# A change to a kernel

A Trainium2 kernel in raw Bass. Each change is traced through the code before it is run; then its result is given, and at the end why.

## The inputs

From the reference program:

~~~python
D_MODEL = 1024
BATCH = 1
SEQ = 256
DEPTH = 2
N_EVEN = (DEPTH + 1) // 2
N_ODD = DEPTH // 2
HEAD_DIM = 64
CONV_W = 3
A_W = D_MODEL // 2
B_W = D_MODEL - A_W
POOL_WINDOWS = (2, 4, 8, 16)
N_POOL = len(POOL_WINDOWS)
POOL_G = B_W // N_POOL
EV_IN_W = 3 * A_W + B_W
MIX_W = A_W + B_W
H_FOX = D_MODEL // (2 * HEAD_DIM)
H_MOBA = D_MODEL // (2 * HEAD_DIM)
H_ATT = H_FOX + H_MOBA
ATT_W = H_ATT * HEAD_DIM
OD_IN_W = 3 * ATT_W + H_FOX
ATTN_SCALE = HEAD_DIM ** -0.5
FOX_Q_BLOCK = 128
MOBA_BLOCK = 256
MOBA_TOPK = 3
MOBA_Q_CHUNK = 32
T5_BUCKETS = 32
T5_MAX_DIST = 128
FORGET_BIAS_INIT = 2.0
D_FF = 2816
RMS_EPS = 1e-6
DEPTH_2 = 1
N_SB_HEADS = 8
N_DIFF_HEADS = 4
N_DIFF_MAPS = 2 * N_DIFF_HEADS
SB_WIDTH = N_SB_HEADS * HEAD_DIM
DIFF_V_DIM = 2 * HEAD_DIM
DIFF_WIDTH = N_DIFF_HEADS * DIFF_V_DIM
DIFF_QK_WIDTH = N_DIFF_MAPS * HEAD_DIM
MIX_WIDTH = SB_WIDTH + DIFF_WIDTH
IN_PROJ_WIDTH = 3 * SB_WIDTH + 2 * DIFF_QK_WIDTH + DIFF_WIDTH
CONV_WIDTH = 3
PLE_DIM = 256
def setup_inputs(seed=0):
    out = dict(first_inputs(seed))
    for name, value in second_inputs(seed + 1).items():
        if name != "x":
            out[name + "_2"] = value
    return out
def setup_inputs(seed=0):
    import zlib
    import numpy as np
    out = dict(_drawn_inputs(seed))
    spreads = {}
    factors = {'ffn_conv_b': 5.917,
     'lambda_q1_2': 6.802,
     'lambda_k1_2': 5.757,
     'lambda_q2_2': 171.904,
     'g_subln_2': 2.678,
     'conv_b_2': 4.535,
     'g_ple_2': 24.791,
     'lambda_k2_2': 64.0}
    for name, (base, spread) in spreads.items():
        noise = np.random.default_rng([zlib.crc32(name.encode()), seed]).standard_normal(out[name].shape)
        drawn = base * np.exp(spread * noise) if base else spread * noise
        out[name] = jnp.asarray(drawn.astype(out[name].dtype))
    for name, factor in factors.items():
        out[name] = (out[name] * factor).astype(out[name].dtype)
    return out
~~~

## The kernel

This version passes the check below. Parts that the changes do not touch are left out, as marked.

~~~python
import math
from contextlib import ExitStack
import concourse.bass as bass
import numpy as np
from concourse import mybir
P = 128
SEQ = 256
D = 1024
DC = D // P
FF = 2816
FC = FF // P
HALF = FC // 2
HD = 64
HEADS = 8
PAIRS = 8
PLE = 256 // P
RING = 4
SLOT = HALF * P
SPAN = 3 * P
TAPS = 3
EPS = 1e-6
NEG = -1e30
BUCKETS = 32
TABLE = 512
ROWS = 2 * HEADS + 1
POOLS = 4
POOL_OUT = 3
WARM_UP = 22
SUBLN_KEEP = 1.0 - (0.8 - 0.6 * math.exp(0.0))
LAMBDA_INIT = 0.8 - 0.6 * math.exp(0.0)
PHASES = [("even_in", 4, DC), ("even_out", 2, DC), ("up0", 11, DC), ("down0", 4, HALF),
          ("qkv0", 6, DC), ("out0", 2, DC), ("up1", 11, DC), ("down1", 4, HALF),
          ("qkv1", 6, DC), ("out1", 2, DC), ("up2", 11, DC), ("down2", 4, HALF),
          ("ple", 2, DC + PLE)]
POOL_SLOTS = {name: (0, 2) for name, _, _ in PHASES} | {"up2": (0, 2, 3)}
VECTORS = [("mix0", DC), ("ffn0", DC), ("mix1", DC), ("ffn1", DC), ("attn2", DC), ("ffn2", DC),
           ("ple", DC), ("final", DC), ("even_taps", TAPS * 4), ("pool_scale", POOLS),
           ("taps0", TAPS * FC), ("bias0", FC), ("taps1", TAPS * FC), ("bias1", FC),
           ("taps2", TAPS * 2 * FC), ("bias2", 2 * FC), ("subln", 1), ("lambdas", 4), ("gate_bias", 1), ("mid", DC)]
MID = 4
COLUMN, VECTOR_COLUMNS = {}, 0
for _name, _n in VECTORS:
    COLUMN[_name] = VECTOR_COLUMNS
    VECTOR_COLUMNS += _n
def build_program(nc, streams, x_in, p_in, vectors_in, pool_in, gate_in, rel_in, onehot_in, count_in, out):
    f32, f32r = mybir.dt.float32, mybir.dt.float32r
    ALU, ACT, AX = mybir.AluOpType, mybir.ActivationFunctionType, mybir.AxisListType
    ds = bass.ds
    base, total = {}, 0
    for name, quads, _ in PHASES:
        base[name] = total
        total += quads
    follow = {PHASES[n][0]: PHASES[n + 1] for n in range(len(PHASES) - 1)}
    quads_of = {name: quads for name, quads, _ in PHASES}
    tiles_of = {name: tiles for name, _, tiles in PHASES}
    ys_base, n = {}, 0
    for name, chunks in (("even_in", 8), ("up0", FC), ("att0", PAIRS), ("up1", FC), ("att1", PAIRS), ("up2", FC)):
        ys_base[name] = n
        n += chunks
# ... lines 60 to 62 left out
    def before(n, *which):
        return sum(k in which for k in kinds[:n])
    def soft_before(n):
        return before(n, "moba", "fox", "diff")
    def stick_before(n):
        return before(n, "stick")
    def ahead(name, i, s):
        if isinstance(i, int) and i == quads_of[name] - 1:
            return (follow[name][0], base[follow[name][0]]) if name in follow else (None, None)
        return name, i + (base[name] + 1)
    EARLY_UNITS = 3
    early_units = [(base[name] + 1, s) for name in ("out0", "out1") for s in range(EARLY_UNITS)]
    def is_early(name, i, s):
        return isinstance(i, int) and (base[name] + i + 1, s) in early_units
    def final_unit(name, i, s):
        return isinstance(i, int) and i == quads_of[name] - 1 and s == RING - 1
    table_dram = nc.dram_tensor("table_dram", (ROWS, TABLE), f32, kind="Internal").ap()
    toeplitz_dram = nc.dram_tensor("toeplitz_dram", (ROWS, P, SEQ), f32, kind="Internal").ap()
    with ExitStack() as ctx:
        def sb(name, shape, dt=f32):
            return ctx.enter_context(nc.sbuf_tensor(name, shape, dt))
        def sem(name):
            return ctx.enter_context(nc.semaphore(name))
# ... lines 86 to 88 left out
        ps = sb("ps", [P, PLE, 2, SEQ], f32r)
        raw = sb("raw", [P, RING, SLOT])
        wh = sb("wh", [P, RING, SLOT], f32r)
        wl = sb("wl", [P, RING, SLOT], f32r)
        qkv = sb("qkv", [P, 3 * DC, SEQ])
        bias = sb("bias", [P, HEADS + 1, SEQ])
# ... lines 95 to 116 left out
        PAD = 16
# ... lines 118 to 124 left out
        def slot(n, a, b):
            return work[:, n, a:b]
        def two(n, width):
            return work[:, n, 0:2 * width].rearrange("p (c t) -> p c t", c=2)
        def halves(n):
            return work[:, n, :].rearrange("p (c t) -> p c t", c=2)
# ... lines 131 to 151 left out
        psum = ctx.enter_context(nc.psum_tensor("psum", [P, 8, 512], f32))
        proj, aux = psum[:, 0:RING, :], psum[:, RING:2 * RING, :]
        QKV_BANKS = 3
# ... lines 155 to 159 left out
        EARLY = QKV_BANKS
        def qkv_bank(u):
            return turned_banks[:, 0, 0:SEQ] if u == EARLY else psum[:, u % QKV_BANKS, 0:SEQ]
# ... lines 163 to 217 left out
        turned_read = sem("turned_read")
        relu_done = sem("relu_done")
        log1p_done = sem("log1p_done")
        soft_done = sem("soft_done")
        stick_done = sem("stick_done")
        diff_copied = sem("diff_copied")
        diff_sum = sem("diff_sum")
        diff_mean = sem("diff_mean")
        diff_guess = sem("diff_guess")
        diff_y = sem("diff_y")
        ple_in = sem("ple_in")
        ple_gate = sem("ple_gate")
        h_final = sem("h_final")
        gained = sem("gained")
        last_scale = sem("last_scale")
        out_ready = sem("out_ready")
        pool_out_ready = sem("pool_out_ready")
        stored = sem("stored")
        flat_ys = ys[:, :, :, :].rearrange("p c a t -> p (c a t)")
        def split_weights(q, s, width):
            if isinstance(q, int) and (q, s) in early_units:
                at = PAIRS * 2 * SEQ + s * 2 * width
                return flat_ys[:, at:at + width], flat_ys[:, at + width:at + 2 * width]
            return wh[:, s, 0:width], wl[:, s, 0:width]
        def unit_bank(name, i, s):
            if name == "out1" and isinstance(i, int) and i == 0 and s == RING - 1:
                return spare_bank
            return proj[:, s:s + 1, 0:SEQ]
        def column(name, m):
            if isinstance(m, int):
                return vec[:, COLUMN[name] + m:COLUMN[name] + m + 1]
            return vec[:, ds(m + COLUMN[name], 1)]
        def each_quad(engine, first, end, body, steps=None, per_quad=0):
            if end - first < 2:
                for i in range(first, end):
                    body(i)
                return
            begun = steps.n if steps else 0
            with engine.Fori(first, end) as i:
                if steps:
                    steps.base, steps.n = (i - first) * per_quad + begun, 0
                body(i)
                if steps:
                    assert steps.n == per_quad, steps.n
# ... lines 262 to 264 left out
            def __init__(self, engine, semaphore):
                self.engine, self.semaphore, self.base, self.n = engine, semaphore, 0, 0
            def mark(self, instruction):
                self.n += 1
                instruction.then_inc(self.semaphore, 1)
                return self.base + self.n
            def wait(self, value):
                self.engine.wait_ge(self.semaphore, value)
            def __call__(self, instruction):
                self.wait(self.mark(instruction))
        block = ctx.enter_context(nc.Block())
        @block.sync
        def _(sp):
            def load_unit(name, i, s):
                tiles = tiles_of[name]
                sp.dma_start(raw[:, s, 0:tiles * P], streams[name][ds(i * RING + s, 1), :, :].rearrange("u p n -> p (u n)"))\
                  .then_inc(raw_landed[s], 16)
            for n in range(4):
                sp.dma_start(h[:, 2 * n:2 * n + 2, :], x_in[:, 2 * n:2 * n + 2, :]).then_inc(x_landed[n], 16)
                if n == 0:
                    sp.dma_start(vec[:, :], vectors_in).then_inc(vectors_landed, 16)
                    load_unit("even_in", 0, 0)
            for s in range(1, RING):
                load_unit("even_in", 0, s)
            for tile, source in ((counts, count_in), (pool_w, pool_in)):
                sp.dma_start(tile, source).then_inc(pool_landed, 16)
            for name, quads, _ in PHASES:
                def load_quad(i):
                    q = i + base[name]
                    for s in range(RING):
                        sp.wait_ge(lo_ready[s], q)
                        load_unit(name, i, s)
                if name == "even_in":
                    load_quad(1)
                    for tile, source in ((p_raw, p_in), (onehot, onehot_in), (rel, rel_in), (gate_w[:, :, :], gate_in)):
                        sp.dma_start(tile, source).then_inc(consts_landed, 16)
                each_quad(sp, 2 if name == "even_in" else 0, quads, load_quad)
            def store(first, end):
                sp.dma_start(out[:, first:end, :], h[:, first:end, :]).then_inc(stored, 16)
# ... lines 304 to 311 left out
        def _(pool):
            steps = Steps(pool, pool_step)
            def split_phase(name, first, end, slots=None):
                tiles = tiles_of[name]
                def split_quad(i):
                    q = i + base[name]
                    for s in slots or POOL_SLOTS[name]:
                        pool.wait_ge(hi_ready, q * RING + s + 1)
                        high, low = split_weights(q, s, tiles * P)
                        nc.gpsimd.tensor_tensor(low, raw[:, s, 0:tiles * P], high.bitcast(f32), ALU.subtract)\
                          .then_inc(lo_ready[s], 1)
# ... lines 323 to 325 left out
                else:
                    each_quad(pool, first, end, split_quad)
            def pick(out_ap, compare, fill, at, pattern, per_row):
                return nc.gpsimd.affine_select(out=out_ap, in_=out_ap, compare_op=compare, fill=fill, base=at, pattern=pattern,
                                               channel_multiplier=per_row)
            split_phase("even_in", 0, 1, slots=(2,))
            nc.gpsimd.memset(neg_ones[:, :], -1.0)
            nc.gpsimd.memset(not_past[:, :], 0.0)
            nc.gpsimd.memset(neg_tri[:, :], -1.0)
            nc.gpsimd.memset(ident[:, :], 0.0)
            steps(nc.gpsimd.memset(sel[:, :, :], 0.0))
            split_phase("even_in", 1, 2)
            pick(ident[:, :], ALU.not_equal, 1.0, 0, [[-1, P]], 1)
            pick(neg_tri[:, :], ALU.is_ge, 0.0, 0, [[-1, P]], 1)
            pick(not_past[:, :], ALU.is_gt, NEG, 0, [[1, P]], -1)
            split_phase("even_in", 2, 3)
            steps(pick(sel[:, :, :], ALU.not_equal, HD ** 0.5, 0, [[-1, HEADS], [0, P]], 1))
            split_phase("even_in", 3, 4)
            pick(sel[:, :, :], ALU.not_equal, HD ** 0.5, -HD, [[-1, HEADS], [0, P]], 1).then_inc(masks_ready, 1)
            for name, quads, _ in PHASES[1:]:
                split_phase(name, 0, quads)
            pool.wait_ge(gained, POOL_OUT)
# ... lines 348 to 351 left out
        def _(act):
            steps = Steps(act, act_step)
            def round_unit(q, s, tiles):
                act.wait_ge(raw_landed[s], (q + 1) * 16)
                if not isinstance(q, int) or q >= 1 and (q, s) not in early_units:
                    act.wait_ge(units_done, q * RING + s - 3)
                nc.scalar.activation(split_weights(q, s, tiles * P)[0], raw[:, s, 0:tiles * P], ACT.Copy).then_inc(hi_ready, 1)
            def round_ahead(name, i, s):
                target, q = ahead(name, i, s)
                if target:
                    round_unit(q, s, tiles_of[target])
            def phase(name, body):
                last = quads_of[name] - 1
                each_quad(act, 0, last, lambda i: body(i))
                body(last)
            def wait_square(n, m):
                act.wait_ge(square_used, m + (DC * n - 1))
            def square_chunk(m, parity):
                nc.scalar.activation(square[:, parity:parity + 1, :], h[:, ds(m, 1), :], ACT.Square).then_inc(square_ready, 1)
            def norm_chunk(n, m, parity):
                wait_square(n, m)
                nc.scalar.activation(xs[:, ds(m, 1), 0, :], h[:, ds(m, 1), :], ACT.Identity,
                                     scale=column(VECTORS[n][0], m)).then_inc(xh_ready, 1)
                if n == MID:
                    nc.scalar.activation(mid_square[:, parity:parity + 1, :], h[:, ds(m, 1), :], ACT.Square, scale=column("mid", m))
                square_chunk(m, parity)
            def norm_root(n):
                if n < 7:
                    nc.scalar.preload_act_table(ACT.Sqrt)
                act.wait_ge(stat_ready, n + 1)
                if n == MID:
                    act.wait_ge(mid_mean, 1)
                    nc.scalar.activation(root, mid_sum, ACT.Sqrt).then_inc(root_ready, 1)
                    nc.scalar.activation(mid_rms, stat, ACT.Sqrt, bias=eps[:, :], scale=1.0 / D).then_inc(mid_root, 1)
                else:
                    nc.scalar.activation(root, stat, ACT.Sqrt, bias=eps[:, :], scale=1.0 / D).then_inc(root_ready, 1)
# ... lines 388 to 399 left out
            def side_input():
                act.wait_ge(consts_landed, 4 * 16)
                nc.scalar.activation(gate_s[:, 0, :, :], gate_w[:, :, :], ACT.Copy)
                nc.scalar.activation(ps[:, :, 0, :], p_raw, ACT.Copy).then_inc(ph_ready, 1)
                act.wait_ge(lam_sum, 1)
                nc.scalar.activation(lam[:, 2:4], aux[:, 1, 0:2], ACT.Exp).then_inc(lam_exp, 1)
            def round_ys(chunk, source, scale=1.0, func=ACT.Copy):
                nc.scalar.activation(ys[:, chunk, 0, :], source, func, scale=scale).then_inc(yh_ready, 1)
            for j in range(quads_of["even_in"]):
                for s in range(RING):
                    round_ahead("even_in", j, s)
                act.wait_ge(pooled, j + 1)
                round_ys(2 * j, aux[:, 0, 0:SEQ], scale=column("pool_scale", j), func=ACT.Identity)
# ... lines 413 to 418 left out
            def residual_out(name, n):
                def body(i):
                    for s in range(RING):
                        final = final_unit(name, i, s)
                        if not final and not is_early(name, i, s):
                            round_ahead(name, i, s)
                        act.wait_ge(bank_read, (i + base[name]) * RING + s + 1)
                        norm_chunk(n, i * RING + s, s % 2)
                        if final:
                            round_ahead(name, i, s)
                phase(name, body)
            def residual_down(name, n):
                def body(i):
                    for s in range(RING):
                        final = final_unit(name, i, s)
                        if not final:
                            round_ahead(name, i, s)
                        if s >= 2:
                            act.wait_ge(bank_read, (i + base[name]) * RING + 2 * (s - 1))
                            norm_chunk(n, i * 2 + (s - 2), s - 2)
                        if final:
                            round_ahead(name, i, s)
                phase(name, body)
            def up(name, layer, func, chunks, both):
                taps, bias_name = f"taps{layer}", f"bias{layer}"
                def last_tap(target, padded, chunk):
                    nc.scalar.activation(target, padded[:, 2:2 + SEQ], ACT.Identity, bias=column(bias_name, chunk),
                                         scale=column(taps, chunk + 2 * chunks)).then_inc(conv_begun, 1)
                def round_product(p, c):
                    act.wait_ge(inner_ready, p + (layer * FC + 1))
                    nc.scalar.activation(ys[:, ds(p, 1), 0, :], up_a[:, c:c + 1, :], ACT.Copy).then_inc(yh_ready, 1)
                def body(i):
                    q = i + base[name]
                    begins = isinstance(i, int) and i == 0
                    for c in range(2):
                        p = i * 2 + c
                        round_ahead(name, i, 2 * c)
                        if begins and c == 0:
                            nc.scalar.preload_act_table(func)
                        act.wait_ge(bank_read, q * RING + 2 * c + 1)
                        last_tap(up_a[:, c, :], up_u[:, c, :], p)
                        if not (begins and c == 0):
                            round_product(p - 1, 1 - c)
                        round_ahead(name, i, 2 * c + 1)
                        act.wait_ge(conv_ready, p + (layer * FC + 1))
                        nc.scalar.activation(up_s[:, c, :], up_a[:, c, :], func).then_inc(gated, 1)
                        if both:
                            act.wait_ge(bank_read, q * RING + 2 * c + 2)
                            last_tap(up_v[:, c, :], up_g[:, c, :], p + FC)
# ... lines 468 to 472 left out
            def attention(layer, name, out_name):
                order = pairs[layer]
                def log1p(n):
                    N = PAIRS * layer + n
                    act.wait_ge(relu_done, stick_before(N) + 1)
                    steps(nc.scalar.activation(stick_l, score_banks[:, :, 0:SPAN], ACT.Abs, scale=HD ** -0.5))
                    steps(nc.scalar.activation(stick_l, stick_l, ACT.Exp, scale=-1.0))
                    nc.scalar.activation(stick_l, stick_l, ACT.Ln, bias=1.0).then_inc(log1p_done, 1)
                def softmax_exp(n):
                    N = PAIRS * layer + n
                    act.wait_ge(logits_done, soft_before(N) + 1)
                    e = scores_sb[n % 2]
                    for half in range(2):
                        for b, (a, z) in enumerate(((0, P), (P, SPAN))):
                            at = 2 * b + half
                            last = nc.scalar.activation(e[:, half, a:z], e[:, half, a:z], ACT.Exp,
                                                        bias=row_max[:, n % 2, at:at + 1],
                                                        accum_out=row_sum[:, n % 2, at:at + 1])
                    last.then_inc(exp_done, 1)
                def copy_turned(n):
                    N = PAIRS * layer + n
# ... lines 494 to 505 left out
                def round_out(n):
                    N = PAIRS * layer + n
                    act.wait_ge(pv_done, N + 1)
                    if order[n][0] != "diff":
                        round_ys(n, out_bank)
                        return
                    if n >= 2:
                        act.wait_ge(ys_ready, ys_base["att1"] + n - 1)
                    nc.scalar.activation(diff_o[n % 2], out_bank, ACT.Copy)
                    nc.scalar.activation(diff_sq, out_bank, ACT.Square).then_inc(diff_copied, 1)
                def diff_root(n):
                    act.wait_ge(diff_mean, n + 1)
                    steps(nc.scalar.activation(diff_r, diff_x, ACT.Ln))
                    nc.scalar.activation(diff_r, diff_r, ACT.Exp, scale=-0.5).then_inc(diff_guess, 1)
                def is_diff(n):
                    return 0 <= n < PAIRS and order[n][0] == "diff"
                def round_next(u):
                    round_ahead(name, u // RING, u % RING)
                def gate_logs():
                    act.wait_ge(fgate_in, 1)
                    steps(nc.scalar.activation(gate_l, gate_z, ACT.Abs))
                    steps(nc.scalar.activation(gate_l, gate_l, ACT.Exp, scale=-1.0))
                    nc.scalar.activation(gate_l, gate_l, ACT.Ln, bias=1.0).then_inc(fgate_log, 1)
                for j in range(PAIRS + 2):
# ... lines 530 to 534 left out
                    if j >= PAIRS:
                        round_out(j - 2)
                    if 0 <= j - 1 < PAIRS and not late:
                        softmax_exp(j - 1)
                    if j < PAIRS:
# ... lines 540 to 557 left out
            def load_bias(layer):
                act.dma_start(bias[:, 0:HEADS, :], toeplitz_dram[layer * HEADS:(layer + 1) * HEADS].rearrange("h p k -> p h k"))\
                   .then_inc(bias_landed, 16)
# ... lines 561 to 582 left out
            norm_root(5)
            up("up2", 2, ACT.Gelu_apprx_tanh, 2 * FC, True)
            residual_down("down2", 6)
            norm_root(6)
            nc.scalar.preload_act_table(ACT.Sigmoid)
            for i in range(quads_of["ple"]):
                for s in range(RING):
# ... lines 590 to 597 left out
                    square_chunk(m, m % 2)
                    nc.scalar.activation(h[:, m, :], h[:, m, :], ACT.Identity, scale=column("final", m)).then_inc(gained, 1)
            norm_root(7)
        @block.vector
        def _(dve):
            steps = Steps(dve, dve_step)
            def split_unit(q, s, tiles):
                dve.wait_ge(hi_ready, q * RING + s + 1)
                high, low = split_weights(q, s, tiles * P)
                nc.vector.tensor_tensor(low, raw[:, s, 0:tiles * P], high.bitcast(f32), ALU.subtract).then_inc(lo_ready[s], 1)
            def split_ahead(name, i, s):
                target, q = ahead(name, i, s)
                if target and s not in POOL_SLOTS[target]:
                    split_unit(q, s, tiles_of[target])
            def phase(name, body, per_quad=0):
                last = quads_of[name] - 1
                each_quad(dve, 0, last, lambda i: body(i), steps, per_quad)
                body(last)
            def norm_low(n, m):
                dve.wait_ge(xh_ready, m + (DC * n + 1))
                nc.vector.scalar_tensor_tensor(xs[:, ds(m, 1), 1, :], h[:, ds(m, 1), :], column(VECTORS[n][0], m),
                                               xs[:, ds(m, 1), 0, :].bitcast(f32), ALU.mult, ALU.subtract).then_inc(xl_ready, 1)
            def add_square(n, m, parity):
                dve.wait_ge(square_ready, m + (DC * n + 1))
                dve.wait_ge(square_used, m + DC * n)
                if n == MID:
                    nc.vector.tensor_tensor(mid_acc[:, :], mid_acc[:, :], mid_square[:, parity, :], ALU.add)
                nc.vector.tensor_tensor(acc[:, :], acc[:, :], square[:, parity, :], ALU.add).then_inc(square_used, 1)
            def norm_scale(n):
                if n == MID:
                    dve.wait_ge(stat_ready, n + 1)
                    steps(nc.vector.tensor_scalar(mid_sum, stat, EPS / D, EPS * EPS, ALU.mult, ALU.add))
                    nc.vector.scalar_tensor_tensor(mid_sum, mid_stat, 1.0 / D, mid_sum, ALU.mult, ALU.add).then_inc(mid_mean, 1)
                dve.wait_ge(root_ready, n + 1)
                steps(nc.vector.reciprocal(rstd[:, :], root))
            def scaled(out_ap, s, q):
                dve.wait_ge(units_done, q * RING + s + 1)
                return nc.vector.tensor_tensor(out_ap, proj[:, s, 0:SEQ], rstd[:, :], ALU.mult)
            def low_ys(chunk, source, name, count):
                dve.wait_ge(yh_ready, count + (ys_base[name] + 1))
                nc.vector.tensor_tensor(ys[:, chunk, 1, :], source, ys[:, chunk, 0, :].bitcast(f32), ALU.subtract)\
                  .then_inc(ys_ready, 1)
            def tap(out_ap, padded, taps, chunk, chunks, k):
                return nc.vector.scalar_tensor_tensor(out_ap, padded[:, k:k + SEQ], column(taps, chunk + k * chunks), out_ap,
                                                      ALU.mult, ALU.add)
# ... lines 643 to 649 left out
            L = COLUMN["lambdas"]
# ... lines 651 to 659 left out
            norm_scale(0)
            for padded, width in ((pool_u, PAD), (pool_a, PAD), (pool_b, PAD), (even_cv, TAPS - 1)):
                last = nc.vector.memset(padded[:, 0:width], 0.0)
            steps(last)
            def small_work():
                A, M = COLUMN["attn2"], COLUMN["mid"]
                nc.vector.tensor_tensor(vec[:, A:A + DC], vec[:, A:A + DC], vec[:, M:M + DC], ALU.mult)
                dve.wait_ge(ph_ready, 1)
                nc.vector.tensor_tensor(gate_s[:, 1, :, :], gate_w[:, :, :], gate_s[:, 0, :, :].bitcast(f32), ALU.subtract)
                nc.vector.tensor_tensor(ps[:, :, 1, :], p_raw, ps[:, :, 0, :].bitcast(f32), ALU.subtract).then_inc(ps_ready, 1)
                dve.wait_ge(table_sum, 1)
                nc.vector.tensor_copy(table, aux[0:ROWS, 2, :]).then_inc(table_ready, 1)
                dve.wait_ge(lam_exp, 1)
                steps(nc.vector.tensor_tensor(lam[:, 4:5], lam[:, 3:4], lam[:, 2:3], ALU.subtract))
                nc.vector.tensor_scalar(lam[:, 5:6], lam[:, 4:5], -LAMBDA_INIT, None, ALU.add)
                nc.vector.tensor_scalar(lam[:, 6:7], column("subln", 0), SUBLN_KEEP, None, ALU.mult)
            for j in range(quads_of["even_in"]):
                scaled(pool_u[:, PAD:PAD + SEQ], 0, j).then_inc(bank_read, 1)
                dve.wait_ge(bank_read, RING * j + 1)
                window, source = 1, pool_u
                for target in (pool_a, pool_b, pool_a, pool_b)[:j + 1]:
                    steps(nc.vector.tensor_tensor(target[:, PAD:PAD + SEQ], source[:, PAD:PAD + SEQ],
                                                  source[:, PAD - window:PAD - window + SEQ], ALU.add))
                    window, source = 2 * window, target
                if j == 0:
                    dve.wait_ge(pool_landed, 2 * 16)
                steps(nc.vector.tensor_tensor(source[:, PAD:2 * PAD], source[:, PAD:2 * PAD], counts[:, j, :], ALU.mult))
                if j >= 1:
                    dve.wait_ge(pooled, j)
                nc.vector.scalar_tensor_tensor(even_p, source[:, PAD:PAD + SEQ], 1.0 / window, pool_u[:, PAD:PAD + SEQ],
                                               ALU.mult, ALU.subtract).then_inc(pooled_in, 1)
                scaled(even_c, 1, j).then_inc(bank_read, 1)
                split_ahead("even_in", j, 1)
                scaled(even_a, 2, j).then_inc(bank_read, 1)
                dve.wait_ge(bank_read, RING * j + 3)
                steps(nc.vector.tensor_tensor(even_cv[:, 2:2 + SEQ], even_c, even_a, ALU.mult))
                steps(nc.vector.tensor_scalar(even_a, even_cv[:, 2:2 + SEQ], column("even_taps", j + 2 * 4), None, ALU.mult))
                steps(tap(even_a, even_cv, "even_taps", j, 4, 1))
                steps(tap(even_a, even_cv, "even_taps", j, 4, 0))
                scaled(even_b, 3, j).then_inc(bank_read, 1)
                dve.wait_ge(bank_read, RING * j + 4)
                nc.vector.tensor_tensor(even_y, even_a, even_b, ALU.mult).then_inc(even_ready, 1)
                if j < quads_of["even_in"] - 1:
                    split_ahead("even_in", j, 3)
                dve.wait_ge(yh_ready, 2 * j + 1)
                nc.vector.scalar_tensor_tensor(ys[:, 2 * j, 1, :], aux[:, 0, 0:SEQ], column("pool_scale", j),
                                               ys[:, 2 * j, 0, :].bitcast(f32), ALU.mult, ALU.subtract).then_inc(ys_ready, 1)
                low_ys(2 * j + 1, even_y, "even_in", 2 * j + 1)
                if j == quads_of["even_in"] - 1:
                    split_ahead("even_in", j, 3)
                if j == 2:
                    small_work()
            def clear_acc():
                steps(nc.vector.memset(acc[:, :], 0.0))
            def residual_out(name, n):
                clear_acc()
                def body(i):
                    q = i + base[name]
                    for s in range(RING):
                        m = i * RING + s
                        dve.wait_ge(units_done, q * RING + s + 1)
                        nc.vector.tensor_tensor(h[:, ds(m, 1), :], h[:, ds(m, 1), :], unit_bank(name, i, s), ALU.add)\
                          .then_inc(bank_read, 1)
                        final = final_unit(name, i, s)
                        if not final and not is_early(name, i, s):
                            split_ahead(name, i, s)
                        dve.wait_ge(bank_read, q * RING + s + 1)
                        norm_low(n, m)
                        add_square(n, m, s % 2)
                        if final:
                            split_ahead(name, i, s)
                phase(name, body)
            def residual_down(name, n):
                clear_acc()
                def body(i):
                    q = i + base[name]
                    split_ahead(name, i, 1)
                    for c in range(2):
                        m = i * 2 + c
                        dve.wait_ge(units_done, q * RING + 3 + c)
                        nc.vector.tensor_tensor(h[:, ds(m, 1), :], h[:, ds(m, 1), :], proj[:, c:c + 1, 0:SEQ], ALU.add)\
                          .then_inc(bank_read, 2)
                        final = final_unit(name, i, 2 + c)
                        if c and not final:
                            split_ahead(name, i, 3)
                        dve.wait_ge(bank_read, q * RING + 2 * c + 2)
                        norm_low(n, m)
                        add_square(n, m, c)
                        if final:
                            split_ahead(name, i, 3)
                phase(name, body)
            def up(name, layer, chunks, both):
                taps, bias_name = f"taps{layer}", f"bias{layer}"
                nc.vector.memset(up_u[:, :, 0:2], 0.0)
                steps(nc.vector.memset(up_g[:, :, 0:2], 0.0))
                def product(p, c, value_unit):
                    dve.wait_ge(gated, p + (layer * FC + 1))
                    if both:
                        dve.wait_ge(value_ready, p + 1)
                    else:
                        dve.wait_ge(bank_read, value_unit)
                    value = up_v[:, c, :] if both else up_g[:, c, 2:2 + SEQ]
                    nc.vector.tensor_tensor(up_a[:, c, :], up_s[:, c, :], value, ALU.mult).then_inc(inner_ready, 1)
                def low_product(p, c):
                    dve.wait_ge(yh_ready, p + (ys_base[name] + 1))
                    nc.vector.tensor_tensor(ys[:, ds(p, 1), 1, :], up_a[:, c:c + 1, :], ys[:, ds(p, 1), 0, :].bitcast(f32),
                                            ALU.subtract).then_inc(ys_ready, 1)
                def body(i):
                    q = i + base[name]
                    begins = isinstance(i, int) and i == 0
                    for c in range(2):
                        p = i * 2 + c
                        begun = (p + layer * FC) * (2 if both else 1) - (layer * FC if both else 0)
                        scaled(up_u[:, c, 2:2 + SEQ], 2 * c, q).then_inc(bank_read, 1)
                        if not (begins and c == 0):
                            product(p - 1, 1 - c, q * RING + 2 * c)
                        dve.wait_ge(conv_begun, begun + 1)
                        steps(tap(up_a[:, c, :], up_u[:, c, :], taps, p, chunks, 1))
                        tap(up_a[:, c, :], up_u[:, c, :], taps, p, chunks, 0).then_inc(conv_ready, 1)
                        split_ahead(name, i, 2 * c)
                        if not (begins and c == 0):
                            low_product(p - 1, 1 - c)
                        scaled(up_g[:, c, 2:2 + SEQ], 2 * c + 1, q).then_inc(bank_read, 1)
                        split_ahead(name, i, 2 * c + 1)
                        if both:
                            dve.wait_ge(conv_begun, begun + 2)
                            steps(tap(up_v[:, c, :], up_g[:, c, :], taps, p + FC, chunks, 1))
                            tap(up_v[:, c, :], up_g[:, c, :], taps, p + FC, chunks, 0).then_inc(value_ready, 1)
# ... lines 788 to 793 left out
            def attention(layer, name, out_name):
                order = pairs[layer]
                def read_out(u):
                    dve.wait_ge(units_done, base[name] * RING + u + 1)
                    nc.vector.tensor_tensor(qkv[:, u, :], qkv_bank(u), rstd[:, :], ALU.mult).then_inc(bank_read, 1)
                def split_next(u):
                    split_ahead(name, u // RING, u % RING)
                def logits(n):
                    N = PAIRS * layer + n
# ... lines 803 to 809 left out
                    S = score_banks
# ... lines 811 to 829 left out
                def normalise(n):
                    N = PAIRS * layer + n
# ... lines 832 to 835 left out
                    if order[n][0] != "diff":
                        for half in range(2):
                            for b, (a, z) in enumerate(spans):
                                at = 2 * b + half
                                last = nc.vector.tensor_scalar(e[:, half, a:z], e[:, half, a:z], inv[:, at:at + 1], None, ALU.mult)
                        last.then_inc(norm_done, 1)
                        return
                    for b in range(2):
                        at = 2 * b + 1
                        last = nc.vector.tensor_scalar(inv[:, at:at + 1], inv[:, at:at + 1], lam[:, 5:6], None, ALU.mult)
                    steps(last)
                    for b, (a, z) in enumerate(spans):
# ... lines 848 to 853 left out
                def relu(n):
                    N = PAIRS * layer + n
                    dve.wait_ge(s_done, N + 1)
                    if n >= 2:
                        dve.wait_ge(t_done, N - 1)
                    nc.vector.tensor_scalar(scores_sb[n % 2], score_banks[:, :, 0:SPAN], 0.0, None, ALU.max).then_inc(relu_done, 1)
                def softplus(n):
                    N = PAIRS * layer + n
                    e = scores_sb[n % 2]
                    dve.wait_ge(log1p_done, stick_before(N) + 1)
                    nc.vector.scalar_tensor_tensor(e, stick_l, HD ** 0.5, e, ALU.mult, ALU.add).then_inc(soft_done, 1)
                def diff_mean_square(n):
                    dve.wait_ge(diff_sum, n + 1)
                    nc.vector.tensor_scalar(diff_x, diff_stat, 1.0 / P, EPS, ALU.mult, ALU.add).then_inc(diff_mean, 1)
                def diff_scale(n):
                    dve.wait_ge(diff_guess, n + 1)
                    steps(nc.vector.tensor_tensor(diff_t, diff_r, diff_r, ALU.mult))
                    steps(nc.vector.scalar_tensor_tensor(diff_t, diff_t, -0.5, diff_x, ALU.mult, ALU.mult))
                    steps(nc.vector.scalar_tensor_tensor(diff_t, diff_t, 1.5, diff_r, ALU.add, ALU.mult))
                    nc.vector.scalar_tensor_tensor(diff_o[n % 2], diff_o[n % 2], lam[:, 6:7], diff_t, ALU.mult, ALU.mult).then_inc(diff_y, 1)
                def is_diff(n):
                    return 0 <= n < PAIRS and order[n][0] == "diff"
                def forget_sums():
                    dve.wait_ge(fgate_log, 1)
                    dve.wait_ge(fgate_in, 1)
                    steps(nc.vector.scalar_tensor_tensor(gate_z, gate_z, 0.0, gate_l, ALU.min, ALU.subtract))
                    steps(nc.vector.tensor_tensor_scan(fcum[0:HEADS, :], neg_fcum[0:HEADS, :], gate_z, 0.0, ALU.add, ALU.add))
                    nc.vector.tensor_scalar(neg_fcum[0:HEADS, :], fcum[0:HEADS, :], -1.0, None, ALU.mult)
                    nc.vector.tensor_scalar(neg_fcum[HD:HD + HEADS, :], fcum[0:HEADS, :], -1.0, None, ALU.mult).then_inc(f_sums, 1)
# ... lines 883 to 887 left out
                for j in range(PAIRS + 2):
                    turn = 0 <= j - 1 < PAIRS
                    late = turn and order[j - 1][0] == "stick"
                    if turn and not late:
                        logits(j - 1)
                    if j < PAIRS:
                        read_out(3 * j)
                    if is_diff(j - 3):
                        diff_scale(j - 3)
                    weighed = 0 <= j - 2 < PAIRS and not is_diff(j - 2)
                    if weighed and j >= PAIRS:
                        low_ys(j - 2, out_bank, f"att{layer}", j - 2)
# ... lines 900 to 924 left out
                    if j == PAIRS:
                        split_ahead(out_name, 0, 1)
                    if layer == 1 and j == 1:
                        dve.wait_ge(mid_root, 1)
# ... lines 929 to 948 left out
            norm_scale(5)
            up("up2", 2, 2 * FC, True)
            residual_down("down2", 6)
            norm_scale(6)
            clear_acc()
            for i in range(quads_of["ple"]):
                q = i + base["ple"]
                for s in range(RING):
                    m = i * RING + s
                    scaled(ple_z[:, m % 2, 0:SEQ], s, q).then_inc(ple_in, 1)
                    split_ahead("ple", i, s)
                    if m:
                        add_square(7, m - 1, (m - 1) % 2)
                    dve.wait_ge(ple_gate, m + 1)
                    nc.vector.tensor_tensor(ple_t[:, m % 2, 0:SEQ], aux[:, s, 0:SEQ], ple_s[:, m % 2, 0:SEQ], ALU.mult)\
                      .then_inc(bank_read, 1)
                    dve.wait_ge(bank_read, q * RING + s + 1)
                    nc.vector.tensor_tensor(h[:, m, :], h[:, m, :], ple_t[:, m % 2, 0:SEQ], ALU.add).then_inc(h_final, 1)
            dve.wait_ge(root_ready, 8)
            nc.vector.reciprocal(rstd[:, :], root).then_inc(last_scale, 1)
            dve.wait_ge(last_scale, 1)
            for m in range(POOL_OUT, DC):
                dve.wait_ge(gained, m + 1)
                nc.vector.tensor_tensor(h[:, m, :], h[:, m, :], rstd[:, :], ALU.mult).then_inc(out_ready, 1)
        @block.tensor
        def _(pe):
            def unit(q, s, bank, inputs, tiles, start=True, stop=True, ready=None, read=None):
                if tiles[0] == 0:
                    pe.wait_ge(lo_ready[s], q + 1)
                    if start and read is not None:
                        pe.wait_ge(bank_read, read)
                high_w, low_w = split_weights(q, s, SLOT if not isinstance(q, int) or (q, s) not in early_units else DC * P)
                for n, t in enumerate(tiles):
                    if ready:
                        ready(t)
                    high, low = inputs(t)
                    first, last = start and n == 0, stop and n == len(tiles) - 1
                    w = slice(t * P, (t + 1) * P)
                    nc.tensor.matmul(bank, high_w[:, w], high, start=first, stop=False)
                    nc.tensor.matmul(bank, high_w[:, w], low, start=False, stop=False)
                    done = nc.tensor.matmul(bank, low_w[:, w], high, start=False, stop=last)
                return done
            ALL = range(DC)
            def slot_read(q, s):
                return None if isinstance(q, int) and q == 0 else q * RING + s - 3
            def begin(q, slots, bank, read, inputs, ready, late=1):
                for s in slots:
                    unit(q, s, bank(s), inputs, range(DC - late), stop=False, ready=ready if s == slots[0] else None, read=read(s))
                for s in slots:
                    unit(q, s, bank(s), inputs, range(DC - late, DC), start=False, ready=ready if s == slots[0] else None)\
                      .then_inc(units_done, 1)
            def slot_bank(s):
                return proj[:, s, 0:SEQ]
            def from_xs(t):
                return xs[:, t, 0, :], xs[:, t, 1, :]
            def from_ys(t):
                return ys[:, t, 0, :], ys[:, t, 1, :]
            def statistics(n):
                pe.wait_ge(square_used, DC * (n + 1))
                last = nc.tensor.matmul(stat, ones[:, :], acc[:, :], start=True, stop=True)
                if n == MID:
                    last = nc.tensor.matmul(mid_stat, ones[:, :], mid_acc[:, :], start=True, stop=True)
                last.then_inc(stat_ready, 1)
            def quad_of(name, inputs):
                def quad(i, slots=range(RING)):
                    q = i + base[name]
                    for s in slots:
                        unit(q, s, slot_bank(s), inputs, ALL, read=slot_read(q, s)).then_inc(units_done, 1)
                return quad
            def from_norm(name, n):
                q, quad = base[name], quad_of(name, from_xs)
                begin(q, (0, 1), slot_bank, lambda s: slot_read(q, s), from_xs, lambda t: pe.wait_ge(xl_ready, DC * n + t + 1))
                statistics(n)
                quad(0, (2, 3))
                each_quad(pe, 1, quads_of[name], quad)
            def out_rest(name):
                each_quad(pe, 1, quads_of[name], quad_of(name, from_ys))
            def down_phase(name, ys_name):
                def quad(i):
                    q = i + base[name]
                    for s in range(RING):
                        b, c = divmod(s, 2)
                        first = isinstance(i, int) and i == 0 and c == 0
                        ready = (lambda t: pe.wait_ge(ys_ready, ys_base[ys_name] + b * HALF + t + 1)) if first else None
                        unit(q, s, slot_bank(c), lambda t: from_ys(b * HALF + t), range(HALF), start=b == 0, stop=b == 1,
                             ready=ready, read=q * RING - 2 + 2 * c).then_inc(units_done, 1)
                quad(0)
                each_quad(pe, 1, quads_of[name], quad)
            def attention(layer, name, out_name, n_norm):
                order = pairs[layer]
                q0 = base[name]
                def qkv_unit(u):
                    read = q0 * RING + (0 if u == EARLY else u - QKV_BANKS + 1)
                    unit(q0 + u // RING, u % RING, qkv_bank(u), from_xs, ALL, read=read).then_inc(units_done, 1)
                def values(n, b, a, z):
                    return qkv[:, 3 * n + 2, b * P + a:b * P + z]
                def scores(n):
                    N = PAIRS * layer + n
# ... lines 1047 to 1076 left out
                def turn(n):
                    N = PAIRS * layer + n
# ... lines 1079 to 1100 left out
                def weigh(n):
                    N = PAIRS * layer + n
# ... lines 1103 to 1123 left out
                def diff_squares(n):
                    pe.wait_ge(diff_copied, n + 1)
                    nc.tensor.matmul(diff_stat, ones[:, :], diff_sq, start=True, stop=True).then_inc(diff_sum, 1)
# ... lines 1127 to 1133 left out
                for j in range(1, PAIRS):
                    late = order[j - 1][0] == "stick"
                    if j == 1:
                        qkv_unit(EARLY)
                    if not late:
                        scores(j - 1)
                    if j > 1:
# ... lines 1141 to 1157 left out
                def out_unit(s, tiles, **flags):
                    ready = (lambda t: pe.wait_ge(ys_ready, ys_base[f"att{layer}"] + t + 1)) if s == 0 else None
                    return unit(out_q, s, unit_bank(out_name, 0, s)[:, 0, :], from_ys, tiles, ready=ready, read=out_q * RING, **flags)
# ... lines 1161 to 1187 left out
            def tables():
                pe.wait_ge(consts_landed, 4 * 16)
                nc.tensor.matmul(aux[0:ROWS, 2, :], rel, onehot, start=True, stop=True).then_inc(table_sum, 1)
                pe.wait_ge(lam_prod, 1)
                nc.tensor.matmul(aux[:, 1, 0:2], ones[:, :], lam[:, 0:2], start=True, stop=True).then_inc(lam_sum, 1)
            def forget_gates():
                pe.wait_ge(ps_ready, 1)
                for t in range(DC):
                    for w, part in ((0, 0), (0, 1), (1, 0)):
                        last = nc.tensor.matmul(gate_bank, gate_s[:, w, t, :], xs[:, t, part, :],
                                                start=t == 0 and w + part == 0, stop=t == DC - 1 and w == 1)
                last.then_inc(fgate_sum, 1)
# ... lines 1200 to 1253 left out
def weight_units(w, order, split=1):
    tiles = w.reshape(-1, P, w.shape[1] // P, P).transpose(2, 1, 0, 3)[order]
    m, _, k, _ = tiles.shape
    return np.ascontiguousarray(tiles.reshape(m, P, split, k // split, P).transpose(0, 2, 1, 3, 4)).reshape(m * split, P, -1)
def channel_columns(v):
    return np.ascontiguousarray(v.reshape(-1, P).T)
def distance_bucket():
    dist = (SEQ - 1 - np.arange(TABLE)).astype(np.int64)
    exact = BUCKETS // 2
    far = np.maximum(dist, 1).astype(np.float32)
    log_b = exact + (np.log(far / np.float32(exact)) / np.float32(math.log(128 / exact)) * (BUCKETS - exact)).astype(np.int64)
    bucket = np.where(dist < exact, np.maximum(dist, 0), np.minimum(log_b, BUCKETS - 1))
    rows = np.zeros((BUCKETS + 1, TABLE), np.float32)
    rows[bucket, np.arange(TABLE)] = 1.0
    rows[BUCKETS, dist < 0] = NEG
    return rows
def kernel(**inputs):
# ... lines 1271 to 1319 left out
    aps = {name: nc.dram_tensor(f"in_{name}", v.shape, mybir.dt.float32, kind="ExternalInput").ap() for name, v in arrays.items()}
    out = nc.dram_tensor("out_0", (P, DC, SEQ), mybir.dt.float32, kind="ExternalOutput").ap()
# ... lines 1322 to 1328 left out
~~~

## The check

Each version is built for the chip and then run in the instruction-level simulator with its race detector on. The run must end, and the outputs must be finite and agree with the reference within bounds. A version can fail by a data race, a semaphore race, a deadlock, NaN or inf, wrong values, a read of memory that it has not written, or a refusal by the build. The simulator fills memory that was never written with NaN and refuses most reads of bytes that still belong to an earlier tile. The race detector takes semaphore waits and drains, with what follows from them, as order. Queue order serves between TensorE's matmuls and transposes, except in the row-tile case below; on another engine it does not order a compute instruction's write after an earlier compute instruction's read, whatever the distance. It also counts as data races, when nothing orders them, two engines on one PSUM bank and 32-partition quadrant, reads included; two matmuls from different row tiles of one tiling mode into one bank and quadrant; and two Pool instructions in which different Q7 cores both read or both write the same 16 partitions, the cores being counted from each operand's start partition. A wait on an engine's compute instruction covers its earlier compute instructions. Most reads of SBUF or PSUM bytes last written under another tensor's name are refused, padding included.

## Change 1, to the kernel above

~~~diff
--- before.py
+++ after.py
@@ -32,7 +32,7 @@
           ("qkv0", 6, DC), ("out0", 2, DC), ("up1", 11, DC), ("down1", 4, HALF),
           ("qkv1", 6, DC), ("out1", 2, DC), ("up2", 11, DC), ("down2", 4, HALF),
           ("ple", 2, DC + PLE)]
-POOL_SLOTS = {name: (0, 2) for name, _, _ in PHASES} | {"up2": (0, 2, 3)}
+POOL_SLOTS = {name: (2,) for name, _, _ in PHASES}
 VECTORS = [("mix0", DC), ("ffn0", DC), ("mix1", DC), ("ffn1", DC), ("attn2", DC), ("ffn2", DC),
            ("ple", DC), ("final", DC), ("even_taps", TAPS * 4), ("pool_scale", POOLS),
            ("taps0", TAPS * FC), ("bias0", FC), ("taps1", TAPS * FC), ("bias1", FC),
@@ -236,8 +236,8 @@
         flat_ys = ys[:, :, :, :].rearrange("p c a t -> p (c a t)")
         def split_weights(q, s, width):
             if isinstance(q, int) and (q, s) in early_units:
-                at = PAIRS * 2 * SEQ + s * 2 * width
-                return flat_ys[:, at:at + width], flat_ys[:, at + width:at + 2 * width]
+                at = PAIRS * 2 * SEQ + s * 2 * DC * P
+                return flat_ys[:, at:at + DC * P], flat_ys[:, at + DC * P:at + 2 * DC * P]
             return wh[:, s, 0:width], wl[:, s, 0:width]
         def unit_bank(name, i, s):
             if name == "out1" and isinstance(i, int) and i == 0 and s == RING - 1:
@@ -688,9 +688,11 @@
                     dve.wait_ge(pooled, j)
                 nc.vector.scalar_tensor_tensor(even_p, source[:, PAD:PAD + SEQ], 1.0 / window, pool_u[:, PAD:PAD + SEQ],
                                                ALU.mult, ALU.subtract).then_inc(pooled_in, 1)
+                split_ahead("even_in", j, 0)
                 scaled(even_c, 1, j).then_inc(bank_read, 1)
                 split_ahead("even_in", j, 1)
                 scaled(even_a, 2, j).then_inc(bank_read, 1)
+                split_ahead("even_in", j, 2)
                 dve.wait_ge(bank_read, RING * j + 3)
                 steps(nc.vector.tensor_tensor(even_cv[:, 2:2 + SEQ], even_c, even_a, ALU.mult))
                 steps(nc.vector.tensor_scalar(even_a, even_cv[:, 2:2 + SEQ], column("even_taps", j + 2 * 4), None, ALU.mult))
@@ -733,6 +735,7 @@
                 clear_acc()
                 def body(i):
                     q = i + base[name]
+                    split_ahead(name, i, 0)
                     split_ahead(name, i, 1)
                     for c in range(2):
                         m = i * 2 + c
@@ -740,8 +743,8 @@
                         nc.vector.tensor_tensor(h[:, ds(m, 1), :], h[:, ds(m, 1), :], proj[:, c:c + 1, 0:SEQ], ALU.add)\
                           .then_inc(bank_read, 2)
                         final = final_unit(name, i, 2 + c)
-                        if c and not final:
-                            split_ahead(name, i, 3)
+                        if not final:
+                            split_ahead(name, i, 2 + c)
                         dve.wait_ge(bank_read, q * RING + 2 * c + 2)
                         norm_low(n, m)
                         add_square(n, m, c)
@@ -977,7 +980,7 @@
                     pe.wait_ge(lo_ready[s], q + 1)
                     if start and read is not None:
                         pe.wait_ge(bank_read, read)
-                high_w, low_w = split_weights(q, s, SLOT if not isinstance(q, int) or (q, s) not in early_units else DC * P)
+                high_w, low_w = split_weights(q, s, SLOT)
                 for n, t in enumerate(tiles):
                     if ready:
                         ready(t)
~~~

### Trace

1. The diff, hunk by hunk.
 - `POOL_SLOTS` becomes `(2,)` for every phase. Slots 0 (all phases) and 3 (up2) leave the Pool engine; `wl[0]`, `wl[3]` and `lo_ready[0]`, `lo_ready[3]` are touched.
 - `split_weights` uses the constant `DC * P` for early units instead of `width`.
 - The DVE even_in loop gains `split_ahead("even_in", j, 0)` and `split_ahead("even_in", j, 2)`.
 - DVE `residual_down` gains a slot 0 split and now offers slot `2 + c` for both c.
 - PE `unit` passes `SLOT` to `split_weights` always.

2. Does the early-unit layout move? Early units belong to out0 and out1, which have 8 tiles, so ACT and the splitters pass width 8 * 128 = 1024, equal to `DC * P`. PE formerly passed `DC * P` for them, and now passes `SLOT` = 1408, which the early branch ignores. For s = 0 the high part starts at 8*2*256 = 4096 and the low part at 5120, as before. Elsewhere PE still gets `wh[:, s, 0:1408]`. The same bytes are addressed, so hunks 2 and 6 are neutral.

3. The effect of hunk 1 must be read through the guard `if target and s not in POOL_SLOTS[target]`. A DVE call for slot 0, formerly void, now acts; a call for slot 2 stays void. Pool runs `for s in slots or POOL_SLOTS[name]`, thus slot 2 only. Each phase therefore needs a DVE call for slots 0, 1 and 3 of every quad. The base values are even_in 0, even_out 4, up0 6, down0 17, qkv0 21, out0 27, up1 29, down1 40, qkv1 44, out1 50.

4. Even_in, quad 0. Pool already called `split_phase("even_in", 0, 1, slots=(2,))`, so slot 0 of quad 0 was split elsewhere. That place is in lines left out (651 to 659 lie just before the loop), and the change does not alter it.

5. Even_in, later quads. At j = 0 the new call splits q = 1, s = 0, waiting `hi_ready >= 5`. ACT gives it after `raw_landed[0] >= 32` and `units_done >= 1`. DVE has already passed `units_done >= 1` in `scaled(..., 0, j)`. SP's load waits `lo_ready[0] >= 1`, which comes from quad 0. At j = 3 the target is even_out, q = 4, waiting `hi_ready >= 17`; ACT needs `units_done >= 13`, also already seen. The waits run forward. The slot 2 call does nothing.

6. Is the write of `wl[0]` by DVE ordered after PE's reads of the old weights? `split_unit` waits on `hi_ready`, and ACT incremented it after `units_done >= q * RING + s - 3`, the completion of the slot's previous unit. The order follows through ACT. Operands are two SBUF inputs and an SBUF output, the form DVE already uses for slot 1.

7. `residual_down`, for example down0 with i = 0, q = 17. DVE first splits (18, 0), needing `hi_ready >= 73`; ACT's `round_ahead(name, i, 0)` comes first in its body and needs `units_done >= 69`, the first unit of quad 17. PE can finish that unit without this DVE trip: its bank wait is 17*4 - 2 = 66, met by earlier reads. Then DVE splits slot 1, adds for c = 0, calls slot 2 (void), and at c = 1 splits slot 3 as before. At the last quad, i = 3, slot 0 of qkv0 is split at the head, and slot 3 goes to the `final` branch. Slots 0, 1 and 3 are covered.

8. `up` calls `split_ahead(name, i, 2 * c)` and `2 * c + 1`, giving 0, 1, 2, 3 every quad; slot 0 becomes live there, and slot 3 of up2 is likewise reached from `residual_down` or `up`. The ple loop calls every s. These places need no new call.

9. `residual_out` calls `split_ahead(name, i, s)` for each s, but only under `not final and not is_early(name, i, s)`. For out0 with i = 0, `is_early` is true for s = 0, 1, 2, because `early_units` contains (28, 0), (28, 1), (28, 2). So the splits of q = 28, slots 0 to 2, must come from somewhere other than this loop. Formerly Pool made slots 0 and 2 of quad 28. Which DVE line makes slot 0 now?

10. The printed DVE attention code has `if j == PAIRS:` followed by `split_ahead(out_name, 0, 1)`. `ahead("out0", 0, 1)` gives q = 0 + 28 = 28, so this is the early unit of slot 1, named explicitly. No companion for `split_ahead(out_name, 0, 0)` is printed. `split_next(u)` uses `name`, which is qkv0; its largest target is q = 27 at u = 20 to 23, so it cannot reach quad 28. Part of attention is left out (900 to 924, 929 to 948), but the diff has no hunk there, and a slot 0 call there would have been void in the former version.

11. Run it. After quad 27, `lo_ready[0]` stands at 28. PE reaches `out_rest`: `unit(28, 0, ...)` waits `pe.wait_ge(lo_ready[0], 29)`. Pool runs only slot 2 of out0. ACT may have rounded the early unit into the `ys` area, raising `hi_ready`, but nobody subtracts.

12. Could a later split supply the 29th increment? The next slot 0 call on DVE is `residual_out` with i = 1, s = 0, targeting up1, q = 29. It stands after `dve.wait_ge(units_done, 28 * 4 + 1)`, that is 113. Only PE's unit (28, 0) raises `units_done` to 113, and PE is stuck before it. SP's load into `raw[0]` for q = 29 also waits `lo_ready[0] >= 29`. PE waits on DVE and DVE on PE: a closed cycle. The same hole exists for out1 at q = 51.

13. Weighing. Steps 2 and 4 to 8 show no race or bad address from the moved work, and no unwritten low half is read, since the `lo_ready` wait blocks PE first. On the printed lines, the early unit of slot 0 in quad 28 has lost its only producer, and this stop would occur on every schedule. The one reservation is an unseen slot 0 call in attention. The forecast is a deadlock in out0's second quad.

Verdict before the run: it deadlocks (chance of passing: 12 in 100).

### Result

The version deadlocked.

~~~text
DeadlockException: Deadlock detected!
simulate(): machine quiescent with 8 timeline(s) still parked — deadlock:
  Core 0: DVE waits for PE, PE waits for DVE.
  The program has branches, so an instruction said to be still to come may never run.
  Core 0: DVE is stuck at I-3253 (TensorTensor, kernel.py:723): units_done (Sem116) is 112 and must be >= 113. PE I-6670 (Matmult, kernel.py:992) would add 1, but comes 24 instructions after I-6646, where PE is stuck; 75 more instructions would add to it.
  Core 0: PE is stuck at I-6646 (EventSemaphore, just before kernel.py:990): lo_ready0 (Sem112) is 28 and must be >= 29. DVE I-3255 (TensorTensor, kernel.py:607) would add 1, but comes 1 instruction after I-3253, where DVE is stuck; 18 more instructions would add to it.
  Core 0: SP is stuck at I-9218 (FusedRegOps, just before kernel.py:280): lo_ready0 (Sem112) is 28 and must be >= 29. DVE I-3255 (TensorTensor, kernel.py:607) would add 1, but comes 1 instruction after I-3253, where DVE is stuck; 18 more instructions would add to it.
  Core 0: PL is stuck at I-721 (TensorTensor, kernel.py:321): hi_ready (Sem111) is 116 and must be >= 119. ACT I-1422 (Activation, kernel.py:358) would add 1, but comes 1 instruction after I-1421, where ACT is stuck; 79 more instructions would add to it.
  Core 0: ACT is stuck at I-1421 (EventSemaphore, just before kernel.py:358): raw_landed0 (Sem100) is 464 and must be >= 480. SP I-333 (DMACopy, kernel.py:280) would add 16, but comes 1 instruction 
~~~

## Why change 1 failed

Another version passed the same check. Against the failing version:

~~~diff
--- before.py
+++ after.py
@@ -32,7 +32,7 @@
           ("qkv0", 6, DC), ("out0", 2, DC), ("up1", 11, DC), ("down1", 4, HALF),
           ("qkv1", 6, DC), ("out1", 2, DC), ("up2", 11, DC), ("down2", 4, HALF),
           ("ple", 2, DC + PLE)]
-POOL_SLOTS = {name: (2,) for name, _, _ in PHASES}
+POOL_SLOTS = {name: (0, 2) for name, _, _ in PHASES}
 VECTORS = [("mix0", DC), ("ffn0", DC), ("mix1", DC), ("ffn1", DC), ("attn2", DC), ("ffn2", DC),
            ("ple", DC), ("final", DC), ("even_taps", TAPS * 4), ("pool_scale", POOLS),
            ("taps0", TAPS * FC), ("bias0", FC), ("taps1", TAPS * FC), ("bias1", FC),
~~~

The change makes every entry of `POOL_SLOTS` equal to `(2,)`, so DVE must split slot 0. For out0's second quad, q = 27 + 1 = 28, `residual_out` skips that split because `is_early` holds for s = 0, 1, 2. The only printed early split on DVE is `split_ahead(out_name, 0, 1)`, for slot 1. Slot 0 of quad 28 therefore has no printed producer, and the message confirms that none ran: `lo_ready0` is 28.

PE waits at `pe.wait_ge(lo_ready[s], q + 1)` for 29. The next DVE split of slot 0 (I-3255, for q = 29) follows I-3253, which needs `units_done` >= 28*4 + 1 = 113. The message shows 112, and the next addition is PE's I-6670, 24 instructions past the stuck one (8 tiles of three matmuls). DVE and PE thus wait on each other. SP needs `lo_ready0` >= 29, ACT needs SP's load, and Pool needs ACT's rounding.

The repair's `(0, 2)` puts slot 0 back on Pool, which supplies the 29th increment, so it is a cure. The rule comes from the code: a wait needs an increment that does not itself depend on that wait. A chip would hang too, since the cycle consists of the program's own semaphore waits.

The trace in hindsight. The forecast was right. Steps 9 to 12 decided it, and their values 28, 29 and 113 match the message.

Step 8 is false where it says slot 3 of up2 is "reached from `residual_down` or `up`": `follow` puts up2 after out1, so its first quad is split from `residual_out`, in the `final` branch; `up` serves the later quads. Step 9's "only" is likewise too strong: `residual_out` also calls `split_ahead(name, i, s)` under `if final:`, but for out0 that call is at i = 1, s = 3 and targets quad 29, so it does not bear on quad 28.

Step 11's "ACT may have rounded the early unit" is settled: `hi_ready` 116 = 29 * 4, so all of quad 28 was rounded. Step 10 rested on left-out attention lines, and the message closes that doubt. The hole at q = 51 in out1 was not run; the passing version lacks it, since Pool takes slot 0 in every phase.

To carry over. When a work item moves from one engine to another through a table such as `POOL_SLOTS`, check each phase's exceptions, here `is_early`, and find for every slot and quad the new engine's call that produces it before the consumer's wait.
